# A change to a kernel

A Trainium2 kernel in raw Bass. Each change is traced through the code before it is run; then its result is given, and at the end why.

## The inputs

From the reference program:

~~~python
D_MODEL = 1024
BATCH = 1
SEQ = 512
DEPTH = 2
GRID_W = 64
D_MIX = D_MODEL
ATTN_WIDTH = D_MIX // 2
SSD_WIDTH = D_MIX - ATTN_WIDTH
HEAD_DIM = 64
N_Q_HEADS = ATTN_WIDTH // HEAD_DIM
N_KV_HEADS = 2
KV_WIDTH = N_KV_HEADS * HEAD_DIM
Q_BLOCK = 128
ROPE_THETA = 10000.0
ROPE_AXIS_DIM = HEAD_DIM // 2
SSD_HEAD_DIM = 64
SSD_HEADS = SSD_WIDTH // SSD_HEAD_DIM
SSD_GROUPS = 2
D_STATE = 128
D_CONV = 5
CONV_PAD = D_CONV // 2
CHUNK = 128
CONV_CH = SSD_WIDTH + 2 * SSD_GROUPS * D_STATE
DT_MIN = 0.001
DT_MAX = 0.1
D_IN_PROJ = ATTN_WIDTH + 2 * KV_WIDTH + SSD_WIDTH + CONV_CH + 2 * SSD_HEADS
D_FF = -(-8 * D_MODEL // (3 * 256)) * 256
EPS = 1e-6
DEPTH_2 = 1
HG_HEADS = 8
HG_HEAD_DIM = 128
HG_WIDTH = HG_HEADS * HG_HEAD_DIM
HG_CHUNK = 64
LRU_WIDTH = D_MODEL
LRU_HEADS = 8
LRU_HEAD_DIM = LRU_WIDTH // LRU_HEADS
LRU_CONV = 4
LRU_C = 8.0
CONV_WIDTH = D_MODEL
CONV_KERNEL = 31
N_BRANCH = 3
D_FF_2 = 2816
_first_inputs = second_inputs
_narrow_inputs = second_inputs
def setup_inputs(seed=0):
    out = dict(first_inputs(seed))
    for name, value in second_inputs(seed + 1).items():
        if name != "x":
            out[name + "_2"] = value
    return out
def setup_inputs(seed=0):
    import zlib
    import numpy as np
    out = dict(_drawn_inputs(seed))
    spreads = {}
    factors = {'q_norm_w': 8.0,
     'k_norm_w': 8.0,
     'cv_dw_b_2': 3.15,
     'cv_ln_g_2': 5.155,
     'cv_ln_b_2': 5.108}
    for name, (base, spread) in spreads.items():
        noise = np.random.default_rng([zlib.crc32(name.encode()), seed]).standard_normal(out[name].shape)
        drawn = base * np.exp(spread * noise) if base else spread * noise
        out[name] = __import__('jax').numpy.asarray(drawn.astype(out[name].dtype))
    for name, factor in factors.items():
        out[name] = (out[name] * factor).astype(out[name].dtype)
    return out
~~~

## The kernel

This version passes the check below. Parts that the changes do not touch are left out, as marked.

~~~python
import numpy as np
import concourse.bass as bass
from concourse import mybir
F32 = mybir.dt.float32
F32R = mybir.dt.float32r
U8 = mybir.dt.uint8
ALU = mybir.AluOpType
ACT = mybir.ActivationFunctionType
AX = mybir.AxisListType.X
P = 128
T = 512
D = 1024
DT = 8
FT = 22
NH = 8
CH = 4
RAW = 4
SPL = 4
LOOK = 3
SLOT = 1024
# ... lines 21 to 27 stand in the diff
LAST = len(LEVELS) + 2
TAPS = 31
MIX_PART = {"hf": 1024, "hq": 0, "hg": 3072, "ca": 6144, "cb": 7168}
MIX_ORDER = [(what, j + i) for j in range(0, 6, 2) for group in (("hf",), ("hq",), ("hg",), ("ca", "cb")) for i in range(2) for what in group]
MIX_ORDER += [(what, j) for group in (("hf", "hq", "hg"), ("ca", "cb")) for j in (6, 7) for what in group]
IN_ORDER = (4, 0, 10, 11, 12, 13, 14, 15, 1, 2, 3, 16, 17)
# ... lines 34 to 40 left out
ADD_SCALE = (1.0, 1.0, 1.0, 1.0, 0.5, 1.0, 0.5)
AFTER_FFN = {2: 0, 5: 1, 6: 2, 8: 3}
AFTER_NORM = {1: 2, 3: 5, 5: 6, 7: 8}
TOKEN_NORM = (0, 2, 6)
GROUP = {
    **dict.fromkeys(["xT", "bT", "zT", "pT"], "turn"),
# ... lines 47 to 53 stand in the diff
    **dict.fromkeys(["shi", "sq", "hsq", "rsq", "rosq", "csq", "sv"], "square"),
    **dict.fromkeys(["root", "hroot", "rroot", "roroot", "croot"], "rooted"),
    **dict.fromkeys(["hlo", "flo", "ylo", "yls", "sslo", "tlo"], "xlow"),
    **dict.fromkeys(["hhi", "fhi", "yhi", "yhs", "sshi", "thi"], "xhigh"),
}
def plan():
# ... lines 60 to 126 left out
SIGNALS = (
# ... lines 128 to 132 left out
    "dve_macc dve_cacc dve_max dve_merge dve_mul dve_nrm dve_own dve_pick dve_runb pe_run dve_rf dve_rf0 "
    "dve_rcs dve_root5 dve_rope dve_ry dve_scale dve_stadd dve_tap dve_ulo dve_w dve_w45 dve_xbt dve_xc dve_xd dve_xlow dve_xscale "
    "dve_xtd pool_ya dve_yl dve_yv dve_yz dve_zout pe_cums pe_dec pe_gates pe_lp pe_off pe_ones pe_pv pe_qk pe_prod "
    "pe_ro pe_sc pe_half pe_slot pe_st pe_token pe_turn pe_yb pe_yt act_ytc pool_sac pe_far pe_near dve_up dve_tots dve_warm dve_rolo act_dt act_qhigh dve_qlow "
).split()
TIMES = {
# ... lines 139 to 158 left out
    "cvsilu": (("act", 0.71467),), "low": (("dve", 1.23),), "ulo": (("dve", 0.80699),), "scale": (("dve", 1.192),),
    "hlo": (("dve", 0.39186),), "acc": (("dve", 0.38239),), "gs": (("dve", 1.005),), "mul": (("dve", 0.64242),),
# ... lines 161 to 164 left out
    "xc": (("dve", 1.2646),), "w": (("dve", 0.7),), "ya": (("pool", 0.64484),), "goff": (("dve", 1.5),),
    "gyb": (("dve", 2.0358),), "zout": (("dve", 0.35826),), "yz": (("act", 0.58785), ("dve", 0.93762),),
    "max": (("dve", 0.7),), "nrm": (("dve", 0.2),), "prs": (("act", 0.86353),), "yv": (("act", 0.37204), ("dve", 0.46663),),
    "hv": (("dve", 0.39296),), "cu": (("dve", 0.71489),), "rf": (("dve", 0.72479),), "tots": (("dve", 1.8794),),
    "up": (("dve", 0.46316),), "pick": (("dve", 0.38827),), "spread": (("act", 0.61122),), "half": (("act", 1.2432),),
    "ry": (("dve", 1.2117),), "ylo": (("dve", 0.6499),), "tap": (("dve", 0.75),), "xbt": (("dve", 1.6509),),
    "ldecay": (("act", 0.59921),), "lclip": (("dve", 1.8772),), "llog": (("act", 0.33339),), "ldiff": (("dve", 1.5808),),
# ... lines 172 to 178 stand in the diff
DELAY = {"v": 0.38043, "zsilu": 0.77358, "pace1": 0.37491, "pace2": 6.0781, "turned": 0.81963, "sums": 0.30369, "ss": 1.401,
         "hsum": 0.075925, "picked": 0.55886, "lru": 5.6906, "sq": 0.27228, "third": 0.17664, "merged": 0.20081, "until": 0.087442}
MAIN_BANKS = (4, 6, 7)
HANDOVER = 0.17528
LOG_EXP = "natural_log_exp_and_others"
FUNCTIONS = {
    **dict.fromkeys("root hroot hsq rroot dta ex dexp gsq exp small rln dd eb roroot ldecay llog lmult croot".split(), LOG_EXP),
    **dict.fromkeys("silu zsilu xsilu cvsilu qsilu gsilu".split(), "silu"),
    **dict.fromkeys("fk qsig gsig cbsig gact bsig".split(), "sigmoid"),
# ... lines 188 to 194 left out
class Order:
    def __init__(self):
# ... lines 197 to 201 left out
        self.bank, self.after = {}, {}
# ... lines 203 to 206 left out
        self.slot_of, self.final, self.low, self.rhs, self.token = {}, {}, {}, {}, {}
        self.first, self.pair_of, self.product_end, self.products = {}, {}, {}, 0
# ... lines 209 to 212 left out
    def add(self, *step):
        group = GROUP.get(step[0], step[0])
        self.count[group] = self.n[step] = self.count.get(group, 0) + 1
        self.steps.append(step)
        t = self.now
        if FUNCTIONS.get(step[0], self.functions) != self.functions:
            self.functions = FUNCTIONS[step[0]]
            self.engine_end["act"] += 1.28
        for engine, us in TIMES.get(step[0], ()):
            t = self.engine_end[engine] = max(t, self.engine_end[engine]) + us
            if engine == "pe":
                self.now = t
            t += HANDOVER
        self.end[step] = t
        return step
# ... lines 228 to 232 left out
    def free(self, key, *evictions):
# ... lines 234 to 236 left out
        self.bank_end[b] = max(self.end[step] for _, step in evictions)
    def load(self):
        if self.next_load < len(self.slots):
            self.add("load", self.next_load)
            self.next_load += 1
# ... lines 242 to 249 stand in the diff
        self.load()
    def slot(self, name, i, r0, c0):
        k = self.next_slot
        self.next_slot += 1
        s = self.slots[k]
        assert s[:3] + (s[4],) == (name, i, r0, c0), (s, name, i, r0, c0)
        self.advance()
        self.run(lambda: k in self.low)
        return k
    def release(self):
        self.used += 1
        self.advance()
# ... lines 262 to 269 left out
    def beat(self):
        while any(c[0] <= self.now for c in self.chains):
# ... lines 272 to 274 left out
    def fill(self, time):
        while self.filler and self.engine_end["dve"] <= time + AHEAD:
# ... lines 277 to 281 left out
    def drain(self):
        while self.filler:
# ... lines 284 to 288 left out
    def run(self, ready=None):
        while self.chains and not (ready and ready()):
# ... lines 291 to 295 left out
    def until(self, *steps):
        while any(self.end.get(s, self.now + 1) > self.now for s in steps):
            yield 0.1
    def added(self, *steps):
        while any(s not in self.n for s in steps):
            yield 0.1
    def room(self, count=1, ring="side"):
        while sum(b not in self.held and self.bank_end[b] <= self.now for b in self.ring[ring]) < count:
            yield 0.1
    def product(self, p, rhs, name, i, c0, rows=((0, DT),)):
# ... lines 306 to 308 left out
        for r0, nr in rows:
            k = self.slot(name, i, r0, c0)
            for r in range(nr):
                self.slot_of[p, r0 + r] = (k, r, nr)
# ... lines 313 to 317 left out
    def product_group(self, rhs, wanted, needs={}):
# ... lines 319 to 322 left out
        for r in range(DT):
            if r in needs:
                self.run(lambda: needs[r] in self.n)
            for p, _, _, _ in wanted:
                self.slot_of[p, r] = (self.final[p], r, DT)
# ... lines 328 to 331 left out
    def product_tokens(self, p, rhs, name, i, c0, rescaled=None):
# ... lines 333 to 335 left out
        for r0 in range(0, DT, 2):
            k = self.slot(name, i, r0, c0)
            self.slot_of[p, r0] = k
# ... lines 339 to 360 left out
    def product_wide(self, p, rhs, name, i, c0, rescaled):
# ... lines 362 to 366 left out
        for r in range(DT):
            k = self.slot(name, i, r, c0)
            self.slot_of[p, r] = k
# ... lines 370 to 379 left out
    def rescale(self, m, p, r0):
        self.run(lambda: ("root", m) in self.n)
        for j in (r0, r0 + 1):
            self.x["scale", m, j] = self.x_now[j]
            self.add("scale", m, j)
        for j in (r0, r0 + 1):
            self.after["hhi", m, j] = (p, j if (p, j) in self.slot_of else r0)
# ... lines 387 to 406 left out
    def mean_square(self, m):
# ... lines 408 to 413 left out
        if m == 5:
            yield DELAY["ss"]
# ... lines 416 to 435 left out
    def ffn(self, f, gate, up, down, i, up0):
        m = NORM_FFN[f]
        for pair in SEVEN:
            at_ = self.slots.index((gate, i, 0, DT, pair * P, P))
            self.pair_of[at_] = self.pair_of[at_ + 1] = (f, pair)
        self.x["sv", f] = list(self.x_now)
        self.advance(SPL)
        self.spawn(self.mean_square(m))
        self.product_group(("U", m), [(("gate", f, 0), gate, i, 0), (("up", f, 0), up, i, up0)])
# ... lines 445 to 447 left out
        for part, rows in zip(PARTS, DOWN):
            for j in part:
                if j + 1 in SEVEN:
                    self.spawn(self.weight_sums(f, j + 1))
                if j in SEVEN:
                    self.seven(f, gate, up, i, up0, j)
                else:
                    self.eight(f, gate, up, i, up0, j)
                self.add("fhi", f, j)
                self.add("flo", f, j)
                if m == 5 and 5 <= j < 5 + DT // 2:
                    self.run(lambda: ("sd", f) in self.n)
# ... lines 460 to 464 left out
            for j in range(DT):
                if part is not PARTS[-1]:
                    self.product(("part", f, j), ("F", f), down, i, j * P, rows)
                    self.x["padd", f, j] = self.x_now[j]
                    self.x_now[j] = self.add("padd", f, j)
# ... lines 470 to 475 left out
    def eight(self, f, gate, up, i, up0, j):
        m = NORM_FFN[f]
        if j > 0:
            self.product(("gate", f, j), ("U", m), gate, i, j * P)
        self.free(("gate", f, j), ("dve_gs", self.add("gs", f, j)))
        self.add("silu", f, j)
        if j > 0:
            self.product(("up", f, j), ("U", m), up, i, up0 + j * P)
        self.free(("up", f, j), ("dve_mul", self.add("mul", f, j)))
    def seven(self, f, gate, up, i, up0, j):
        keys = ("seven", f, j, 0), ("seven", f, j, 1), ("seven", f, j, 2)
        for key in keys:
            self.take(key)
        slots = self.slot(gate, i, 0, j * P), self.slot(up, i, 0, up0 + j * P)
        self.slot_of["seven", f, j] = slots
        self.run(lambda: ("tlo", f, j, 1) in self.n)
# ... lines 492 to 511 left out
        self.add("mul", f, j)
    def combined(self, f):
        yield self.add("sv", f)
        for k in range(4):
            if k < 3:
                done = self.add("ss", f, k)
            else:
                done = self.add("sd", f)
            yield done
            yield self.add("sshi", f, k)
# ... lines 522 to 528 stand in the diff
            yield ("thi", f, j, k)
            self.add("tlo", f, j, k)
    def last_tile(self, f, down, i, j):
        p = ("out", ADD_FFN[f], j)
        self.rhs[p] = ("F", f)
        self.take((*p, 0))
        self.take((*p, 1))
        for r0, nr in DOWN[-1]:
            k = self.slot(down, i, r0, j * P)
            for r in range(nr):
                self.slot_of[p, r0 + r] = (k, r, nr)
# ... lines 540 to 543 left out
        for r in PARTS[-1]:
            _, i, nr = self.slot_of[p, r]
# ... lines 546 to 550 left out
    def last_half(self, h):
        self.add("hadd", h)
        yield self.add("hsq", h)
# ... lines 554 to 556 left out
        yield self.add("hsum", h)
# ... lines 558 to 628 left out
    def attention(self, l):
        yield from self.until(("v", l))
        for u in range(NH // 2 * CH):
# ... lines 632 to 636 left out
            while self.tokens_wait:
# ... lines 638 to 652 left out
    def to_tokens(self, l):
# ... lines 654 to 657 left out
        for i in range(2):
            self.take(("xT", l, i), "side")
            last = self.add("xT", l, i)
        yield last
# ... lines 662 to 751 left out
    def ssd_gate(self, l, c, offs):
        yield from self.until(("zout", l, c - 2) if c >= 2 else ("stadd", l, 2, 1))
        self.add("ya", l, c)
# ... lines 755 to 831 left out
    def recurrences(self, *pair):
# ... lines 833 to 837 left out
        for k in range(len(LEVELS) + 1):
            if k > 0:
                for i in pair:
                    up = self.add("up", i, k)
# ... lines 842 to 845 left out
            for i in pair:
                last = self.add("lp", i, k)
# ... lines 848 to 1123 left out
        for _ in range(2):
# ... lines 1125 to 1131 left out
def build(nc, xkeep, stream, xin, vecs, consts, masks, limits, rope, hbias, gates, out):
# ... lines 1133 to 1175 left out
    WT = sb("WT", 200, [2, T]), sb("WT2", 214, [2, T])
# ... lines 1177 to 1195 left out
    DTR = sb("DTR", 206.25, [CH, 16])
# ... lines 1197 to 1205 left out
    SD = sb("SD", 130, [7, CH, 16])
# ... lines 1207 to 1221 left out
    QB, KB = (QKF[:, i * T:(i + 2) * T].rearrange("p (a b) -> p a b", a=2) for i in (0, 2))
# ... lines 1223 to 1230 left out
    SGA = sb("SGA", 152, [2, T])
# ... lines 1232 to 1254 left out
    S = {name: nc.alloc_semaphore(name) for name in SIGNALS}
# ... lines 1256 to 1260 left out
    s_w = [nc.alloc_semaphore(f"s_w{i}") for i in range(RAW)]
# ... lines 1262 to 1264 left out
    for _, _, _, nr, _, ncol in o.slots:
# ... lines 1266 to 1277 left out
    def slot_tiles(k):
        part = slice(0, o.slots[k][3] * o.slots[k][5])
        return WR[:, k % RAW, part], WHI[:, k % SPL, part], WLO[:, k % SPL, part]
# ... lines 1281 to 1286 left out
    def block_weights(f, j, u):
        k_gate, k_up = o.slot_of["seven", f, j]
# ... lines 1289 to 1330 left out
        def wait_ge(self, sem, value):
            if self.passed.get(id(sem), 0) < value:
                self.passed[id(sem)] = value
                self.engine.wait_ge(sem, value)
    def weights_split(q, k):
        q.wait_ge(S["dve_low"], n[o.low[k]])
    def emptied(q, key):
        for signal, step in o.after[key]:
# ... lines 1339 to 1358 left out
    def tensor_engine(e):
# ... lines 1360 to 1367 left out
        for _ in range(3):
            e.matmul(PS[7][:, :], WARM[:, 0:P], WARM[:, :], start=True, stop=True)
        for step in o.steps:
            kind, *a = step
            if kind == "row":
# ... lines 1373 to 1382 left out
                if right == "H":
                    xhi, xlo = HHI[:, r, :], HLO[:, r, :]
                    q.wait_ge(S["dve_xlow"], n["hlo", of[0], r])
# ... lines 1386 to 1388 left out
                elif right == "split" and of[0] == 3:
                    xhi, xlo = MHI[:, r, :], MLO[:, r, :]
                    q.wait_ge(S["dve_xlow"], n["yls", 3, r])
                elif right == "F":
                    xhi, xlo = FHI[:, r % PART, :], FLO[:, r % PART, :]
                    q.wait_ge(S["dve_xlow"], n["flo", of[0], r])
                else:
# ... lines 1396 to 1400 left out
                    elif right == "heads":
                        q.wait_ge(S["dve_xlow"], n["ylo", r])
                    else:
                        q.wait_ge(S["dve_xlow"], n["yls", of[0], r])
# ... lines 1405 to 1409 left out
            elif kind == "srow":
                f, j, u, r = a
                bank, half, fresh = PRODUCTS[u]
                k_gate, k_up = o.slot_of["seven", f, j]
                out = PS[o.bank["seven", f, j, bank]][:, HALVES[half]]
                if r == 0:
# ... lines 1416 to 1420 left out
                    elif u == 1:
                        q.wait_ge(S["dve_xlow"], n["tlo", f, j, 1])
                        q.wait_ge(S["dve_xlow"], n["sslo", f, 3])
# ... lines 1424 to 1512 left out
            elif kind == "hrow":
# ... lines 1514 to 1521 left out
                q.wait_ge(S["dve_xlow"], n["flo", o.rhs[p][1], r])
# ... lines 1523 to 1529 left out
            elif kind == "hsum":
                h, = a
                q.wait_ge(S["act_square"], n["hsq", h])
# ... lines 1533 to 1640 left out
            elif kind == "qk":
# ... lines 1642 to 1645 left out
                for i in range(2):
                    emptied(q, ("qk", l, 2 * u + i))
                    out, left = PS[o.bank["qk", l, 2 * u + i]][:, :], query(2 * m + i)[:, c * P:(c + 1) * P]
                    e.matmul(out, left, KDS[0][:, m // 2, :], start=True, stop=False)
                    t = e.matmul(out, left, KDS[1][:, m // 2, :], start=False, stop=True)
# ... lines 1651 to 1666 left out
            elif kind == "lp":
                j, k = a
                emptied(q, step)
                left, right = KB[:, j % 2, :], QB[:, j % 2, :]
                if k > 0:
                    q.wait_ge(S["dve_up"], n["up", j, k])
# ... lines 1673 to 1676 left out
                if k < len(LEVELS):
                    for c in range(CH):
                        for b in (0, 64):
                            block = slice(c * P + b, c * P + b + 64)
                            t = e.matmul(out[b:b + 64, 64 * c:64 * c + 64], left[:, block], right[:, block], start=True, stop=True)
                else:
                    for c in range(CH):
                        t = e.matmul(out[64 * (c % 2):64 * (c % 2) + 64, 64 * (c // 2):64 * (c // 2) + 64],
                                     left[:, c * P:c * P + 64], right[:, c * P + 64:(c + 1) * P], start=True, stop=True)
                t.then_inc(S["pe_lp"], 1)
            elif kind == "near":
# ... lines 1688 to 1691 left out
                q.wait_ge(S["dve_up"], n["up", j, LAST - 1])
                e.matmul(PS[o.bank["crossa", j]][:, 0:P], kx[:, 0:P], qx[:, P:2 * P], start=True, stop=True)
                e.matmul(PS[o.bank["crossb", j]][:, 2 * P:3 * P], kx[:, 2 * P:3 * P], qx[:, 3 * P:T], start=True, stop=True).then_inc(S["pe_near"], 1)
            elif kind == "far":
                j, = a
                kx, qx = KB[:, j % 2, :], QB[:, j % 2, :]
                q.wait_ge(S["dve_up"], n["up", j, LAST])
# ... lines 1699 to 1737 left out
    def scalar_engine(e):
        q = Waits(e)
        own = [0]
        def settle(instruction):
            own[0] += 1
            instruction.then_inc(S["act_own"], 1)
            q.wait_ge(S["act_own"], own[0])
        def inverse_root(dst, src, count, eps, signal):
            settle(e.activation(dst, src, ACT.Ln, bias=eps, scale=1.0 / count))
            e.activation(dst, dst, ACT.Exp, scale=-0.5).then_inc(S[signal], 1)
# ... lines 1748 to 1750 left out
        for step in o.steps:
# ... lines 1752 to 1756 left out
            if kind == "high":
                k, = a
                raw, hi, lo = slot_tiles(k)
                q.wait_ge(s_w[k % RAW], 16 * (k // RAW + 1))
                if k >= SPL:
                    q.wait_ge(S["pe_slot"], k - SPL + 1)
                if k in o.pair_of and k - 1 in o.pair_of:
                    hi, raw = hi[:, T:2 * T], raw[:, T:2 * T]
                e.copy(hi, raw).then_inc(S["act_high"], 1)
            elif kind == "sv":
# ... lines 1767 to 1771 left out
                for r in range(4):
                    t = e.activation(SV[:, r, :], X[:, 4 + r, HALVES[1]], ACT.Copy, scale=norm_weight(NORM_FFN[f], 4 + r))
                t.then_inc(S["act_square"], 1)
            elif kind == "sshi":
                f, k = a
                q.wait_ge(S["dve_scale"], n["ss", f, k] if k < 3 else n["sd", f])
                if k == 3:
                    for r in range(4):
                        t = e.activation(SUMS[3][:, r, :], SV[:, r, :], ACT.Copy, scale=norm_weight(NORM_FFN[f], r))
                    settle(t)
# ... lines 1782 to 1788 stand in the diff
                       ).then_inc(S["act_xhigh"], 1)
            elif kind == "snap":
                f, j, k = a
                q.wait_ge(S["dve_xlow"], n["tlo", f, j, 1])
                q.wait_ge(S["pe_prod"], o.product_end[f, j, 2 * k])
                e.copy((P1, Q5)[k], PS[o.bank["seven", f, j, 2 * k]][:, HALVES[0]]).then_inc(S["act_uhi"], 1)
            elif kind == "uhi":
# ... lines 1796 to 1799 left out
                e.activation(HHI[:, j, :], X[:, j, :], ACT.Copy, scale=norm_weight(m, j)).then_inc(S["act_uhi"], 1)
            elif kind == "sq":
                m, j = a
                x_ready(q, o.x[step])
                if m in AFTER_FFN:
                    q.wait_ge(S["dve_mul"], n["mul", AFTER_FFN[m], FT - 1])
# ... lines 1806 to 1811 left out
                if m == 5:
                    e.activation(HF[:, 1, :] if j == 0 else SQ[:, 1, :], X[:, j, :], ACT.Square, scale=VEC[:, NORM_COLUMN[4] + j:NORM_COLUMN[4] + j + 1])
# ... lines 1814 to 1817 left out
            elif kind == "root":
# ... lines 1819 to 1822 left out
                if m == 5:
                    settle(e.activation(ACC[:, :], total, ACT.Ln, bias=vec("eps"), scale=1.0 / D))
                    e.activation(RS[:, :], ACC[:, :], ACT.Exp, scale=-1.0).then_inc(S["act_root5"], 1)
                    settle(e.activation(ACC[:, :], ACC[:, :], ACT.Exp, scale=-0.5))
                    q.wait_ge(S["dve_root5"], 1)
                    settle(e.activation(RS[:, :], RS[:, :], ACT.Ln, bias=vec("eps"), scale=1.0 / D))
                    e.activation(RS[:, :], RS[:, :], ACT.Exp, scale=-0.5).then_inc(S["act_rooted"], 1)
                elif m in TOKEN_NORM:
                    e.activation(RS[:, :], total, ACT.Ln, bias=vec("eps"), scale=1.0 / D)
                    settle(e.activation(RSC[:, :], PS[o.bank["sum", m, 1]][:, 0:CH], ACT.Ln, bias=vec("eps"), scale=1.0 / D))
                    e.activation(RSC[:, :], RSC[:, :], ACT.Exp, scale=-0.5)
                    e.activation(RS[:, :], RS[:, :], ACT.Exp, scale=-0.5).then_inc(S["act_rooted"], 1)
# ... lines 1835 to 1842 left out
            elif kind == "hsq":
                h, = a
                q.wait_ge(S["dve_add"], n["hadd", h])
                q.wait_ge(S["dve_acc"], n["acc", 8, DT - 3])
                e.activation(SQ[:, (DT - 1) % 2, HALVES[h]], X[:, DT - 1, HALVES[h]], ACT.Square).then_inc(S["act_square"], 1)
            elif kind == "hroot":
                h, = a
                q.wait_ge(S["pe_ones"], n["hsum", h])
                q.wait_ge(S["dve_xlow"], n["flo", 3, FT - 1])
                inverse_root(HF[:, 1, HALVES[h]], PS[o.bank["sum", 8, h]][:, HALVES[h]], D, vec("eps"), "act_rooted")
            elif kind == "hhi":
                m, j = a
                q.wait_ge(S["dve_scale"], n["scale", m, j])
                q.wait_ge(S["pe_slot"], o.slot_of[o.after[step]] + 1)
# ... lines 1857 to 1861 left out
            elif kind == "fhi":
                f, j = a
                q.wait_ge(S["dve_mul"], n["mul", f, j])
# ... lines 1865 to 1867 left out
            elif kind == "zsilu":
# ... lines 1869 to 1872 left out
                e.activation(Z[:, c, 0:WIDE], PS[o.bank["z", l, c]][:, 0:WIDE], ACT.Silu, scale=RSC[:, c:c + 1])
                e.activation(Z[:, c, WIDE:T], rest, ACT.Silu, scale=RSC[:, c:c + 1]).then_inc(S["act_zsilu"], 1)
# ... lines 1875 to 1881 left out
            elif kind == "conv0":
                l, j = a
                done(q, ("xbc", l, j))
                e.activation(XBC[:, j, :], PS[o.bank["xbc", l, j]][:, :], ACT.Copy, scale=col(l, "cw", 16 + j)).then_inc(S["act_conv0"], 1)
# ... lines 1886 to 1896 left out
            elif kind == "v":
# ... lines 1898 to 1900 left out
                for c in range(CH):
                    at_ = 256 * (c % 2) + T - WIDE
                    t = e.activation(V[:, c, :], PS[o.bank["z", l, "rest", c // 2]][:, at_:at_ + P], ACT.Copy, scale=RSC[:, c:c + 1])
                t.then_inc(S["act_v"], 1)
            elif kind == "rsq":
                l, t = a
                q.wait_ge(S["act_raw"], n["raw", l, 2 + t])
                q.wait_ge(S["dve_xlow"], n["hlo", 2 * l, DT - 1])
# ... lines 1909 to 1917 left out
            elif kind == "qhi":
# ... lines 1919 to 1922 left out
                for src, high, low in halves(l, t):
                    last = e.copy(high, src)
                last.then_inc(S["act_qhigh"], 1)
# ... lines 1926 to 1941 left out
            elif kind == "dta":
                l, = a
                q.wait_ge(S["dve_chain"], 2 * l + 1)
                e.activation(SD[:, 1, :, :], SD[:, 0, :, :], ACT.Exp, scale=-1.0).then_inc(S["act_chain"], 1)
# ... lines 1946 to 1975 left out
            elif kind == "yz":
                l, i = a
                q.wait_ge(S["pe_turn"], n["zT", l, i])
                e.activation(YHI[:, 4 + i, :], PS[o.bank["zT", l, i]][:, :], ACT.Copy, scale=col(l, "sn", i)).then_inc(S["act_yz"], 1)
# ... lines 1980 to 1989 left out
            elif kind == "prs":
# ... lines 1991 to 1993 left out
                e.activation(PRS[PR_OF[i]], PRS[PR_OF[i]], ACT.Copy, scale=RIN[:, k:k + 1]).then_inc(S["act_prs"], 1)
# ... lines 1995 to 2006 left out
            elif kind == "small":
# ... lines 2008 to 2010 left out
                e.activation(SMT[:, 1, :], SMT[:, 1, :], ACT.Exp, scale=-1.0).then_inc(S["act_chain"], 1)
                q.wait_ge(S["dve_chain"], 7)
                e.activation(SMT[:, 3, :], SMT[:, 2, :], ACT.Ln).then_inc(S["act_chain"], 1)
            elif kind == "fk":
# ... lines 2015 to 2018 left out
                if j >= 2:
                    q.wait_ge(S["dve_up"], n["up", j - 2, LAST])
# ... lines 2021 to 2023 left out
                e.activation(KB[:, p, :], PS[o.bank["hf", j]][:, :], ACT.Sigmoid, bias=NEGB[:, j:j + 1], scale=-1.0).then_inc(S["act_fk"], 1)
# ... lines 2025 to 2072 left out
            elif kind == "rosq":
# ... lines 2074 to 2078 left out
                if j > 0:
                    q.wait_ge(S["dve_xlow"], n["ylo", j - 1])
# ... lines 2081 to 2091 left out
            elif kind == "cv0":
# ... lines 2093 to 2096 left out
                e.activation(CVA[:, j % 2, :], CU[:, j, :], ACT.Identity, bias=vec("cvb", j),
                             scale=vec("cvw", 8 * (TAPS - 1) + j)).then_inc(S["act_cv0"], 1)
# ... lines 2099 to 2114 left out
            elif kind == "xb0":
# ... lines 2116 to 2119 left out
                else:
                    q.wait_ge(S["dve_xlow"], n["ylo", 7])
                e.activation(XBS[j % 2][:, :], LX[:, j % 2, :], ACT.Identity, bias=vec("lcb", j), scale=vec("lcw", 24 + j)).then_inc(S["act_xb0"], 1)
            elif kind == "gact":
# ... lines 2124 to 2129 left out
                e.activation(GT[:, :], GR[:, :], ACT.Tanh, scale=C8[:, j:j + 1]).then_inc(S["act_tanh"], 1)
            elif kind == "ldecay":
                j, = a
                e.activation(GA[:, :], GR[:, :], ACT.Exp, scale=C8[:, j:j + 1])
            elif kind == "llog":
                j, = a
                q.wait_ge(S["dve_gt"], n["lclip", j])
                settle(e.activation(GM[:, :], GT[:, :], ACT.Ln, scale=-2.0))
                e.activation(GT[:, :], GT[:, :], ACT.Ln, bias=vec("one"), scale=-1.0).then_inc(S["act_gln"], 1)
            elif kind == "lmult":
                j, = a
                q.wait_ge(S["dve_gd"], n["ldiff", j])
                e.activation(GM[:, :], GM[:, :], ACT.Exp, scale=0.5).then_inc(S["act_gm"], 1)
# ... lines 2143 to 2167 left out
            elif kind == "mu":
                q.wait_ge(S["pe_ones"], n["mean",])
                q.wait_ge(S["dve_yl"], n["yl", 7])
                e.activation(LMU[:, :], PS[o.bank["mean",]][:, :], ACT.Copy, scale=1.0 / D).then_inc(S["act_mu"], 1)
# ... lines 2172 to 2180 left out
            elif kind == "cvsilu":
                j, = a
                q.wait_ge(S["dve_cscale"], n["cscale", j])
                e.activation(CU[:, j, :], CU[:, j, :], ACT.Silu, bias=vec("cvn", j), scale=vec("cvg", j)).then_inc(S["act_cvsilu"], 1)
    def vector_engine(e):
# ... lines 2186 to 2188 left out
        def settle(instruction):
            own[0] += 1
            instruction.then_inc(S["dve_own"], 1)
            q.wait_ge(S["dve_own"], own[0])
        q.wait_ge(s_head, 16)
        for step in o.steps:
            kind, *a = step
            if kind == "low":
                k, = a
                raw, hi, lo = slot_tiles(k)
                q.wait_ge(S["act_high"], n["high", k])
                if k in o.pair_of and k - 1 in o.pair_of:
                    raw, hi, lo = raw[:, T:2 * T], hi[:, T:2 * T], lo[:, T:2 * T]
                e.tensor_tensor(lo, raw, hi.bitcast(F32), ALU.subtract).then_inc(S["dve_low"], 1)
            elif kind == "ss":
# ... lines 2204 to 2208 left out
                if k > 0:
                    q.wait_ge(S["dve_scale"], n["ss", f, k - 1])
# ... lines 2211 to 2217 left out
                t.then_inc(S["dve_scale"], 1)
            elif kind == "sd":
                f, = a
                q.wait_ge(S["dve_scale"], n["ss", f, 0])
                e.tensor_tensor(SV[:, :, :], X[:, 0:4, HALVES[1]], X[:, 0:4, HALVES[0]], ALU.subtract).then_inc(S["dve_scale"], 1)
            elif kind == "sslo":
                f, k = a
# ... lines 2225 to 2244 stand in the diff
                e.tensor_tensor(TLO[:, 2 * k:2 * k + 2, :].rearrange("p u c -> p (u c)"), WT[k][:, :, :].rearrange("p u c -> p (u c)"),
                                THI[:, 2 * k:2 * k + 2, :].rearrange("p u c -> p (u c)").bitcast(F32), ALU.subtract
                                ).then_inc(S["dve_xlow"], 1)
            elif kind == "dd":
                f, j = a
                q.wait_ge(S["act_uhi"], n["snap", f, j, 0])
                q.wait_ge(S["pe_prod"], o.product_end[f, j, 1])
                e.tensor_tensor(DD, PS[o.bank["seven", f, j, 1]][:, HALVES[0]], P1, ALU.subtract).then_inc(S["dve_gs"], 1)
            elif kind == "ww":
                f, j = a
                q.wait_ge(S["pe_prod"], o.product_end[f, j, 5])
                settle(e.tensor_tensor(WW, PS[o.bank["seven", f, j, 1]][:, HALVES[0]], P1, ALU.subtract))
                if j >= 2:
                    q.wait_ge(S["dve_mul"], n["mul", f, j - 2])
                e.tensor_tensor(SQ[:, j % 2, HALVES[1]], PS[o.bank["seven", f, j, 0]][:, HALVES[1]], WW, ALU.subtract
                                ).then_inc(S["dve_gs"], 1)
            elif kind == "gs" and a[1] in SEVEN:
                f, j = a
                rooted(q, NORM_FFN[f])
                q.wait_ge(S["pe_slot"], o.slot_of["seven", f, j][0] + 1)
                e.tensor_tensor(SQ[:, j % 2, HALVES[0]], PS[o.bank["seven", f, j, 0]][:, HALVES[0]], RS[:, HALVES[0]], ALU.mult)
                q.wait_ge(S["dve_gs"], n["ww", f, j])
                e.tensor_tensor(SQ[:, j % 2, HALVES[1]], SQ[:, j % 2, HALVES[1]], RS[:, HALVES[1]], ALU.mult).then_inc(S["dve_gs"], 1)
            elif kind == "cc":
# ... lines 2269 to 2272 left out
                q.wait_ge(S["pe_slot"], o.slot_of["seven", f, j][1] + 1)
                e.tensor_tensor(UP2[:, HALVES[0]], PS[o.bank["seven", f, j, 2]][:, HALVES[0]], DD, ALU.add).then_inc(S["dve_gs"], 1)
            elif kind == "mul" and a[1] in SEVEN:
# ... lines 2276 to 2279 left out
                e.tensor_tensor(HF[:, j % 2, :], SQ[:, j % 2, :], UP2, ALU.mult).then_inc(S["dve_mul"], 1)
            elif kind == "padd":
# ... lines 2282 to 2323 left out
            elif kind == "scale":
# ... lines 2325 to 2327 left out
                if j >= 2:
                    q.wait_ge(S["dve_xlow"], n["hlo", m, j - 2])
                e.scalar_tensor_tensor(HF[:, j % 2, :], X[:, j, :], norm_weight(m, j), RS[:, :], ALU.mult, ALU.mult).then_inc(S["dve_scale"], 1)
# ... lines 2331 to 2339 left out
            elif kind == "hlo":
                m, j = a
                q.wait_ge(S["act_xhigh"], n["hhi", m, j])
                e.tensor_tensor(HLO[:, j, :], HF[:, j % 2, :], HHI[:, j, :].bitcast(F32), ALU.subtract).then_inc(S["dve_xlow"], 1)
            elif kind == "gs":
                f, j = a
                rooted(q, NORM_FFN[f])
                done(q, ("gate", f, j))
                if j >= 2:
                    q.wait_ge(S["dve_mul"], n["mul", f, j - 2])
                e.tensor_tensor(SQ[:, j % 2, :], PS[o.bank["gate", f, j]][:, :], RS[:, :], ALU.mult).then_inc(S["dve_gs"], 1)
            elif kind == "mul":
                f, j = a
                q.wait_ge(S["act_silu"], n["silu", f, j])
                done(q, ("up", f, j))
                if j >= 2:
                    q.wait_ge(S["act_xhigh"], n["fhi", f, j - 2])
                e.tensor_tensor(HF[:, j % 2, :], SQ[:, j % 2, :], PS[o.bank["up", f, j]][:, :], ALU.mult).then_inc(S["dve_mul"], 1)
            elif kind == "flo":
                f, j = a
                q.wait_ge(S["act_xhigh"], n["fhi", f, j])
                e.tensor_tensor(FLO[:, j % PART, :], HF[:, j % 2, :], FHI[:, j % PART, :].bitcast(F32), ALU.subtract).then_inc(S["dve_xlow"], 1)
# ... lines 2362 to 2373 left out
            elif kind == "hadd":
# ... lines 2375 to 2386 left out
            elif kind == "hscale":
# ... lines 2388 to 2390 left out
                if j == DT - 1:
                    q.wait_ge(S["dve_add"], n["hadd", h])
# ... lines 2393 to 2436 left out
            elif kind == "qlo":
                l, t = a
                q.wait_ge(S["act_qhigh"], n["qhi", l, t])
                for src, high, low in halves(l, t):
                    last = e.tensor_tensor(low, src, high.bitcast(F32), ALU.subtract)
                last.then_inc(S["dve_qlow"], 1)
# ... lines 2443 to 2446 left out
            elif kind == "dta":
                l, = a
                x0, sd = DTR[:, :, :], [SD[:, i, :, :] for i in range(7)]
                q.wait_ge(S["dve_dt"], n["dt", l])
                settle(e.tensor_scalar(sd[0], x0, -1.0, None, ALU.mult))
                e.tensor_tensor(sd[0], sd[0], x0, ALU.max).then_inc(S["dve_chain"], 1)
                q.wait_ge(S["act_chain"], 3 * l + 1)
                e.tensor_scalar(sd[2], sd[1], 1.0, None, ALU.add).then_inc(S["dve_chain"], 1)
                q.wait_ge(S["act_chain"], 3 * l + 3)
                q.wait_ge(S["dve_chain"], 2 * l + 2)
                settle(e.tensor_scalar(sd[2], sd[2], -1.0, None, ALU.add))
                settle(e.tensor_tensor(sd[2], sd[1], sd[2], ALU.subtract))
                e.tensor_scalar(sd[0], x0, 0.0, None, ALU.max)
                settle(e.tensor_tensor(sd[3], sd[3], sd[2], ALU.add))
                settle(e.tensor_tensor(sd[4], sd[0], sd[3], ALU.add))
                q.wait_ge(S["act_chain"], 3 * l + 2)
                settle(e.tensor_scalar(SD[:, 5, 0, :], SD[:, 5, 0, :], -1.0, None, ALU.mult))
                e.tensor_tensor(sd[6], sd[4], SD[:, 5, 0, :].unsqueeze(1).to_broadcast([P, CH, 16]), ALU.mult).then_inc(S["dve_da"], 1)
# ... lines 2465 to 2528 left out
            elif kind == "goff":
# ... lines 2530 to 2532 left out
                q.wait_ge(S["pool_ya"], n["ya", l, c])
# ... lines 2534 to 2626 left out
            elif kind == "up":
# ... lines 2628 to 2633 left out
                elif k < LAST:
                    h = 2 ** (k - 2)
                    q.wait_ge(S["dve_tots"], n["tots", j])
                    q.wait_ge(S["dve_up"], n["up", j, k - 1])
# ... lines 2638 to 2656 left out
            elif kind == "ry":
# ... lines 2658 to 2660 left out
                if j > 0:
                    q.wait_ge(S["dve_xlow"], n["ylo", j - 1])
                settle(e.scalar_tensor_tensor(HF[:, 0, :], PS[o.bank["ro", j]][:, :], vec("hgn"), RS[:, :], ALU.mult, ALU.mult))
                e.tensor_tensor(HF[:, 0, :], HF[:, 0, :], GB[:, j % 2, :], ALU.mult).then_inc(S["dve_ry"], 1)
            elif kind == "ylo":
                j, = a
                q.wait_ge(S["act_xhigh"], n["yhi", j])
                e.tensor_tensor(YLO[:, j, :], HF[:, 0, :], YHI[:, j, :].bitcast(F32), ALU.subtract).then_inc(S["dve_xlow"], 1)
# ... lines 2669 to 2705 left out
            elif kind == "merge":
                x, j = a
                gate = SGA[:, j % 2, :] if x < 2 else third_gate(j)
# ... lines 2709 to 2711 left out
                if x == 0:
                    e.tensor_tensor(MG[:, j, :], gate, got, ALU.mult).then_inc(S["dve_merge"], 1)
                else:
                    settle(e.tensor_tensor(gate, gate, got, ALU.mult))
                    q.wait_ge(S["dve_merge"], n["merge", x - 1, j])
                    e.tensor_tensor(MG[:, j, :], MG[:, j, :], gate, ALU.add).then_inc(S["dve_merge"], 1)
            elif kind == "yls":
# ... lines 2719 to 2722 left out
                e.tensor_tensor(lo[:, j, :], src, hi[:, j, :].bitcast(F32), ALU.subtract).then_inc(S["dve_xlow"], 1)
# ... lines 2724 to 2746 left out
                e.tensor_tensor(CU[:, j, :], CU[:, j, :], RS[:, :], ALU.mult).then_inc(S["dve_cscale"], 1)
    def gpsimd_engine(e):
        q = Waits(e)
        for step in o.steps:
            kind, *a = step
            if kind == "spill":
# ... lines 2753 to 2758 stand in the diff
                e.dma_start(LIM[:, :, :], limits).then_inc(s_lim, 16)
            elif kind == "back":
                i, j = a
                if j == 0 and i < 2:
                    q.wait_ge(S["dve_yz"], n["yz", i, 3])
                    q.wait_ge(S["dve_yv"], n["yv", i, 2 * NH - 1])
                elif j == 0:
                    q.wait_ge(S["dve_xlow"], n["yls", 1, 7])
                e.dma_start(X[:, j, :], xkeep[:, j * T:(j + 1) * T]).then_inc(s_back[j], 16)
            elif kind == "ya":
# ... lines 2769 to 2778 left out
                e.tensor_tensor(by_head(YA[:, :]), by_head(XST[:, c, :]), heads_by(col(l, "dsk", 0, 8)), ALU.mult).then_inc(S["pool_ya"], 1)
# ... lines 2780 to 2785 left out
    def sync_engine(e):
        q = Waits(e)
        e.dma_start(VEC[:, 0:DT], vecs[:, 0:DT]).then_inc(s_head, 16)
        for step in o.steps:
# ... lines 2790 to 2793 left out
            elif kind == "constants":
                e.dma_start(VEC[:, DT:nvec], vecs[:, DT:nvec]).then_inc(s_con, 16)
                e.dma_start(CON[:, :, :], consts).then_inc(s_con, 16)
            elif kind == "load":
                k, = a
# ... lines 2799 to 2805 stand in the diff
            elif kind == "tables":
                l, = a
                if l > 0:
                    q.wait_ge(S["pe_slot"], o.final["out", 1, 7] + 1)
                e.dma_start(COS[:, :], rope[:, 0:T]).then_inc(s_rope, 16)
# ... lines 2811 to 2829 left out
            elif kind == "gwload":
                j, = a
                if j < 2:
                    q.wait_ge(S["dve_up"], n["up", 6, LAST])
# ... lines 2834 to 2871 left out
def kernel(**inputs):
# ... lines 2873 to 2875 left out
    a = {k: np.asarray(v) for k, v in inputs.items()}
# ... lines 2877 to 2931 left out
~~~

## The check

Each version is built for the chip and then run in the instruction-level simulator with its race detector on. The run must end, and the outputs must be finite and agree with the reference within bounds. A version can fail by a data race, a semaphore race, a deadlock, NaN or inf, wrong values, a read of memory that it has not written, or a refusal by the build. The simulator fills memory that was never written with NaN and refuses most reads of bytes that still belong to an earlier tile.

## Change 1, to the kernel above

~~~diff
--- before.py
+++ after.py
@@ -21,7 +21,7 @@
 PARTS = (range(0, 11), range(11, 22))
 PART = 11
 DOWN = (((0, 6), (6, 5)), ((11, 6), (17, 5)))
-SEVEN = range(4, FT, 2)
+SEVEN = range(5, FT, 2)
 PRODUCTS = ((0, 0, True), (1, 0, True), (2, 0, True), (0, 1, False), (0, 0, False), (1, 0, False), (2, 0, False))
 HALVES = (slice(0, T // 2), slice(T // 2, T))
 LEVELS = (1, 2, 4, 8, 16, 32, 64)
@@ -47,7 +47,8 @@
     **dict.fromkeys(["add", "hadd", "padd"], "add"),
     **dict.fromkeys(["uhi", "snap"], "uhi"),
     **dict.fromkeys(["gs", "dd", "ww", "cc"], "gs"),
-    **dict.fromkeys(["scale", "ss", "sd", "tsum"], "scale"),
+    **dict.fromkeys(["scale", "ss", "sd"], "scale"),
+    **dict.fromkeys(["ya", "tsum"], "ya"),
     **dict.fromkeys(["xscale", "hscale"], "xscale"),
     **dict.fromkeys(["sum", "hsum", "rmm", "romm", "cmm", "mean"], "ones"),
     **dict.fromkeys(["acc", "slo"], "acc"),
@@ -172,7 +173,7 @@
     "lmult": (("act", 0.62954),), "lscan": (("dve", 1.732),), "yl": (("dve", 0.46665),), "merge": (("dve", 1.9494),),
     "hrow": (("pe", 0.28709),), "srow": (("pe", 0.36),), "snap": (("act", 0.4),), "dd": (("dve", 0.45),), "ww": (("dve", 1.0),),
     "cc": (("dve", 0.95),), "sv": (("act", 1.4),), "ss": (("dve", 1.8),), "sd": (("dve", 1.25), ("act", 1.4)), "sshi": (("act", 1.03),),
-    "sslo": (("dve", 1.23),), "tsum": (("dve", 3.0),), "thi": (("act", 1.03),), "tlo": (("dve", 1.23),), "padd": (("dve", 2.5532),), "hadd": (("dve", 0.48237),), "hsq": (("act", 0.63007),), "hsum": (("pe", 0.51453),),
+    "sslo": (("dve", 1.23),), "tsum": (("pool", 1.2),), "thi": (("act", 1.03),), "tlo": (("dve", 1.23),), "padd": (("dve", 2.5532),), "hadd": (("dve", 0.48237),), "hsq": (("act", 0.63007),), "hsum": (("pe", 0.51453),),
     "hroot": (("act", 1.5269),), "hscale": (("dve", 0.75962),), "yls": (("dve", 0.24215),), "cen": (("dve", 1.2194),),
     "cscale": (("dve", 0.59131),),
 }
@@ -242,8 +243,12 @@
     def advance(self, look=LOOK):
         while self.next_split < min(self.next_slot + look, self.used + SPL, len(self.slots)):
             k = self.next_split
+            if k - RAW in self.pair_of and not self.summed(self.pair_of[k - RAW]):
+                break
             self.next_split += 1
             self.spawn(self.split(k, self.add("high", k)))
+    def summed(self, pair):
+        return ("tsum", *pair, 3) in self.n
     def split(self, k, high):
         yield from self.until(high)
         self.low[k] = self.add("low", k)
@@ -522,7 +527,12 @@
             self.add("sslo", f, k)
     def weight_sums(self, f, j):
         yield from self.added(("sslo", f, 3))
-        yield self.add("tsum", f, j)
+        last = max(k for k, pair in self.pair_of.items() if pair == (f, j))
+        while last - RAW not in self.low:
+            yield 0.1
+        for i in range(4):
+            yield self.add("tsum", f, j, i)
+        self.advance()
         for k in range(2):
             self.add("thi", f, j, k)
         for k in range(2):
@@ -1782,7 +1792,7 @@
                 e.copy(SHI[:, k, :, :].rearrange("p r t -> p (r t)"), combination(f, k)).then_inc(S["act_xhigh"], 1)
             elif kind == "thi":
                 f, j, k = a
-                q.wait_ge(S["dve_scale"], n["tsum", f, j])
+                q.wait_ge(S["pool_ya"], n["tsum", f, j, 2 * k + 1])
                 if j - 2 in SEVEN:
                     q.wait_ge(S["pe_slot"], o.slot_of["seven", f, j - 2][1] + 1)
                 e.copy(THI[:, 2 * k:2 * k + 2, :].rearrange("p u c -> p (u c)"), WT[k][:, :, :].rearrange("p u c -> p (u c)")
@@ -2225,20 +2235,6 @@
                 q.wait_ge(S["act_xhigh"], n["sshi", f, k])
                 e.tensor_tensor(SLO[:, k, :, :].rearrange("p r t -> p (r t)"), combination(f, k),
                                 SHI[:, k, :, :].rearrange("p r t -> p (r t)").bitcast(F32), ALU.subtract).then_inc(S["dve_xlow"], 1)
-            elif kind == "tsum":
-                f, j = a
-                k_gate, k_up = o.slot_of["seven", f, j]
-                (gate, _, _), (up, _, _) = slot_tiles(k_gate), slot_tiles(k_up)
-                for k in (k_gate, k_up):
-                    q.wait_ge(s_w[k % RAW], 16 * (k // RAW + 1))
-                if j - 2 in SEVEN:
-                    q.wait_ge(S["dve_mul"], n["mul", f, j - 2])
-                else:
-                    q.wait_ge(S["dve_xlow"], n["sslo", f, 3])
-                settle(e.tensor_tensor(WT[0][:, 0, :], gate[:, 0:T], up[:, 0:T], ALU.add))
-                e.tensor_tensor(WT[1][:, 0, :], up[:, 0:T], up[:, T:2 * T], ALU.add)
-                settle(e.tensor_tensor(WT[0][:, 1, :], WT[0][:, 0, :], up[:, T:2 * T], ALU.add))
-                e.tensor_tensor(WT[1][:, 1, :], WT[0][:, 1, :], gate[:, T:2 * T], ALU.add).then_inc(S["dve_scale"], 1)
             elif kind == "tlo":
                 f, j, k = a
                 q.wait_ge(S["act_xhigh"], n["thi", f, j, k])
@@ -2753,6 +2749,22 @@
                 for done_x in o.x[step]:
                     x_ready(q, done_x)
                 e.dma_start(xkeep, X[:, :, :].rearrange("p a b -> p (a b)")).then_inc(s_spill, 16)
+            elif kind == "tsum":
+                f, j, i = a
+                k_gate, k_up = o.slot_of["seven", f, j]
+                (gate, _, _), (up, _, _) = slot_tiles(k_gate), slot_tiles(k_up)
+                if i == 0:
+                    for k in (k_gate, k_up):
+                        q.wait_ge(s_w[k % RAW], 16 * (k // RAW + 1))
+                    if j - 2 in SEVEN:
+                        q.wait_ge(S["dve_mul"], n["mul", f, j - 2])
+                    else:
+                        q.wait_ge(S["dve_xlow"], n["sslo", f, 3])
+                else:
+                    q.wait_ge(S["pool_ya"], n[step] - 1)
+                left, right = ((gate[:, 0:T], up[:, 0:T]), (WT[0][:, 0, :], up[:, T:2 * T]), (up[:, 0:T], up[:, T:2 * T]),
+                               (WT[0][:, 1, :], gate[:, T:2 * T]))[i]
+                e.tensor_tensor(WT[i // 2][:, i % 2, :], left, right, ALU.add).then_inc(S["pool_ya"], 1)
             elif kind == "limits":
                 l, = a
                 q.wait_ge(S["dve_rope"], n["rope", l, 4])
@@ -2799,7 +2811,7 @@
                 if k >= RAW:
                     q.wait_ge(S["dve_low"], n[o.low[k - RAW]])
                     if k - RAW in o.pair_of:
-                        q.wait_ge(S["dve_scale"], n[("tsum", *o.pair_of[k - RAW])])
+                        q.wait_ge(S["pool_ya"], n[("tsum", *o.pair_of[k - RAW], 3)])
                 size = o.slots[k][3] * o.slots[k][5]
                 src = stream[offset[k]:offset[k] + P * size].rearrange("(p n) -> p n", p=P)
                 e.dma_start(WR[:, k % RAW, 0:size], src).then_inc(s_w[k % RAW], 16)
~~~

### Trace

1. The hunks, in order.
- `SEVEN = range(5, FT, 2)`: the seven-product tiles become 5, 7, ..., 21 instead of 4, ..., 20. There are nine either way.
- `GROUP`: `tsum` leaves the count of `scale` and joins `ya`.
- `TIMES`: `tsum` moves to "pool".
- `advance` gains a `break`, with the helper `summed`.
- `weight_sums` waits for `last - RAW in self.low`, adds four `tsum` steps, then calls `advance`.
- `thi` waits on `pool_ya` instead of `dve_scale`.
- The DVE `tsum` block goes and a GpSimd block comes, touching WR, WT, WT2, `s_w`, `dve_mul`, `dve_xlow` and `pool_ya`.
- `load` waits on `pool_ya` for `tsum` 3.

2. Are the four sums the same? The removed code gives WT[0][0]=gate0+up0, WT[1][0]=up0+up1, WT[0][1]=WT[0][0]+up1 and WT[1][1]=WT[0][1]+gate1. The new destination is `WT[i // 2][:, i % 2, :]`. Step i=0 writes [0][0]=gate0+up0; i=1 writes [0][1]=WT[0][0]+up1; i=2 writes [1][0]=up0+up1; i=3 writes [1][1]=WT[0][1]+gate1. All four agree. The slots hold 8·128=1024 columns, so `T:2*T` stays inside.

3. Is the operation legal on GpSimd? Every operand is an SBUF slice of [128, 512], with no PSUM. `tlo` uses WT beside `THI.bitcast(F32)` without casting WT, and `low` uses `raw` the same way, so both serve as plain fp32. The Trainium skill (GPSIMD page) lists elementwise `tensor_tensor` as slower there, not forbidden; it also warns that consecutive Pool instructions do not order the cores. Each of these sums stays in its own partitions, and i≥1 also waits `pool_ya >= n[step] - 1`.

4. Does sharing `pool_ya` confuse counts? `ya` and `tsum` share one group, and each increments by 1 on the same queue in step order. For i=1, `n[step] - 1` is either tsum 0 itself or a later `ya` in that queue. A Q7 core begins N+1 only after its share of N, so completion of N+1 implies completion of N, and increments keep order. `goff` waits `n["ya", l, c]`, a grouped number. On the other side, `scale`, `ss` and `sd` lose the tsum counts and also lose those increments, so `dve_scale` stays consistent.

5. Does each reader of WT wait enough? `thi` k=0 waits tsum 1, which covers [0][0] and [0][1]; k=1 waits tsum 3, which covers [1][0] and [1][1]. `tlo` waits `act_xhigh` of `thi`, so DVE is ordered behind Pool through ACT.

6. Can Pool overwrite WT too early? For j=7, i=0 waits `dve_mul` of mul 5. The products that mul 5 consumes need `tlo(f,5,1)` (`srow` u=1), so both thi and tlo of tile 5 have read WT. For j=5, 3 is not in SEVEN and the wait is on `sslo f 3`; that carries all DVE's earlier waits, which is what covers earlier users of those bytes. The names at the same addresses are left out, so an alias touched by DVE after sslo 3 cannot be excluded from the print. For j=21 the predecessor is mul 19.

7. Are the raw slots protected? Let pair 5 sit in slots s and s+1. Pool waits both `s_w` values. The load of s+4 waits `dve_low` for s and `pool_ya` for tsum 3; s+5 does the same. So the wait on `s_w[k % RAW]` cannot be met by a later load, and WR is not overwritten while Pool reads it.

8. Can the queues lock? Tile 4 takes s-2 and s-1, tile 5 s and s+1, tile 6 s+2 and s+3, tile 7 s+4 and s+5. Load s+4 enters sync after low(s), possibly before tsum 5 is planned. tsum 5 needs loads s and s+1, which precede s+4 in that queue, and high(s+2) and high(s+3) use loads ahead of it as well. high(s+4) would hold up ACT, and `advance` breaks until `("tsum", f, 5, 3)` is in `n`.

9. `self.advance()` stands before the `thi` steps. Could high(s+4) precede thi 5 on ACT while waiting `pe_slot >= s+1`, a release that itself needs thi 5? `advance` also requires `next_split < self.used + SPL`. For k=s+4 that means used ≥ s+1, reached only by a release of slot s, while `seven` first runs until `tlo(f,5,1)` is in `n`. This order cannot occur.

10. Does tsum j get planned before what it waits for? `weight_sums(j)` is spawned at the head of tile j-1, after mul j-2 was added. Its new loop requires low[last-4], whose `split` calls `self.load()`. With the loads started RAW ahead of `low` at first (those lines are left out), this puts load(last) into sync.

11. The part boundary is new: tile 10 spawns `weight_sums(f, 11)`, but 16 down slots come before pair 11 at t, t+1. The chain idles until low[t-3], which look-ahead reaches during those down products; it then adds its steps, and `seven(11)` runs until tlo. High(t+4) is needed only after `seven(11)`. A bare `run()` between would spin; the printed calls in these functions carry predicates, and the remaining lines are left out.

12. The last tile: 21 is now a seven tile. `o.final["up", f, 21]` is no longer set by `product`; no printed line reads it, though unseen lines could. `mul` 21 exists for `sq` and for FT-1 uses. `cc` waits the up slot of 21, so mul 21 implies PE has finished with THI, TLO and SHI there. FFN 2 begins on X that depends on all of FFN 1's tiles, so its `sshi` writes follow. Parity buffers SQ[:, j % 2] and HF[:, j % 2] are still guarded by mul j-2 in `ww`; the guard lines in the seven-tile `mul` are left out.

13. Could earlier Pool work block tsum? `spill`, `back` and `limits` wait on X, yz, yv, yls and rope; their plan positions are not printed. `ya` belongs to the SSD stage, so its waits do not depend on a tsum of the same FFN.

14. Weighing: the sums, counts, slot reuse and plan guards close on printed lines, and no certain fault was met. What remains is unseen: a bare `run()` at the part boundary, a key for tile 21's up product, or an alias of WT. The riskiest new access is Pool's read of WR, closed by `q.wait_ge(S["pool_ya"], n[("tsum", *o.pair_of[k - RAW], 3)])`. The forecast is a pass, with deadlock the likeliest alternative.

Verdict before the run: it passes the check (chance of passing: 75 in 100).

### Result

The version passed the check. It also gave the right result on a Trainium2 chip.

## Why change 1 passed

A near version deadlocked:

~~~text
DeadlockException: Deadlock detected!
simulate(): machine quiescent with 15 timeline(s) still parked — deadlock:
  Core 0: DVE waits for ACT, ACT waits for PL, PL waits for SP, SP waits for DVE.
  Core 0: DVE is stuck at I-17637 (TensorTensor, kernel.py:2233): act_xhigh (Sem137) is 28 and must be >= 29. ACT I-23095 (TensorCopy, kernel.py:1790) would add 1, but ACT is stuck at it; 203 more instructions would add to it.
  Core 0: ACT is stuck at I-23095 (TensorCopy, kernel.py:1790): pool_ya (Sem190) is 16 and must be >= 18. PL I-26337 (TensorTensor, kernel.py:2759) would add 1, but comes 1 instruction after I-26336, where PL is stuck; 135 more instructions would add to it.
[cut]
~~~

From that version to this one:

~~~diff
--- before.py
+++ after.py
@@ -244,6 +244,10 @@
         while self.next_split < min(self.next_slot + look, self.used + SPL, len(self.slots)):
             k = self.next_split
+            if k - RAW in self.pair_of and not self.summed(self.pair_of[k - RAW]):
+                break
             self.next_split += 1
             self.spawn(self.split(k, self.add("high", k)))
+    def summed(self, pair):
+        return ("tsum", *pair, 3) in self.n
     def split(self, k, high):
         yield from self.until(high)
@@ -524,6 +528,10 @@
     def weight_sums(self, f, j):
         yield from self.added(("sslo", f, 3))
+        last = max(k for k, pair in self.pair_of.items() if pair == (f, j))
+        while last - RAW not in self.low:
+            yield 0.1
         for i in range(4):
             yield self.add("tsum", f, j, i)
+        self.advance()
         for k in range(2):
             self.add("thi", f, j, k)
~~~

The place most likely to break is the cycle through the raw-weight slots. `tsum` waits for both slots of its pair (`q.wait_ge(s_w[k % RAW], 16 * (k // RAW + 1))`). The load of slot k waits `dve_low` of slot k - RAW. `tlo` waits for `thi`, and `thi` waits for `tsum`. If DVE's in-order program has `tlo` ahead of `low` of slot last - RAW, nothing can move.

The near version shows this. DVE is stuck at a TensorTensor that fits `tlo` by line position, with `act_xhigh` at 28 of 29. ACT is stuck at the `thi` copy, with `pool_ya` at 16 of 18. I-26337 would be the 17th increment, likely the i=0 sum. PL is held one instruction earlier, by SP, likely at an `s_w` wait. SP waits for DVE.

`while last - RAW not in self.low:` keeps this version right: `low` of last - RAW is added before any `tsum`, `thi` or `tlo` of that pair, so DVE can release the load first. The `break` in `advance` would keep `high` of a slot that reuses a pair's slot out of the plan until `tsum` 3 is there, but by step 9 the bound `self.used + SPL` already does so, and the later `self.advance()` would only resume a look-ahead that the `break` had stopped. No run separates the two guards; the printed cycle matches the first.

The rule, in-order engine programs with blocking waits, comes from the code and the message.

The trace in hindsight. The forecast was right. Step 10 came nearest: it named the loop that "requires low[last-4]", but only as putting load(last) into sync. It did not say that `low` must precede `tlo` on DVE, which is the cycle the near run shows. Step 8 noted that the pair's loads precede load s+4 without asking what those loads themselves wait for. Step 14 named deadlock as the likeliest alternative, but it called Pool's read of WR the riskiest new access and did not name this loop.

One clause of step 12 is false: the wait on `mul` j-2 in `ww` guards SQ, not HF, which `ww` does not write. HF is read by `fhi` and `flo`, so its reuse needs a guard on those reads, as the eight-tile `mul` has for the read by `fhi` in its wait on `fhi` of j-2; the guard lines of the seven-tile `mul` are left out.

Steps 6, 10, 11, 12 and 13 leaned on left-out lines: aliases of WT, the initial loads, a bare `run()`, the up key of tile 21, and the waits of `ya`. The pass settles these for the simulator run, and the separate chip run gave the right result.

To carry over. When work moves to another engine whose result gates a step on the old engine, follow the loads it waits for back to the old engine, and check that the step freeing their slot is planned before the gated step in that engine's order.
